# A change to a kernel

A Trainium2 kernel in raw Bass. Each change is traced through the code before it is run; then its result is given, and at the end why.

## The inputs

From the reference program:

~~~python
D_MODEL = 1024
BATCH = 1
SEQ = 512
DEPTH = 2
F32 = jnp.float32
N_MIXERS = 4
N_META = 16
EXPAND = 2
D_INNER = EXPAND * D_MODEL
RMS_EPS = 1e-6
LN_EPS = 1e-5
ROPE_THETA = 10000.0
Q_BLOCK = 128
HY_SHORT = 3
HY_EMB = 33
HY_BANDS = (HY_EMB - 1) // 2
HY_HIDDEN = 64
HY_SHORT_DECAY_PCT = 0.3
HY_LONG_DECAY_PCT = 1.5
HY_DECAY_TARGET = 1e-2
HY_FILTER_EPS = 1e-6
DA_HEAD_DIM = 64
DA_V_DIM = 2 * DA_HEAD_DIM
DA_HEADS = D_INNER // DA_V_DIM
DA_QK = DA_HEADS * 2 * DA_HEAD_DIM
DA_NORM_EPS = 1e-5
GDN_HEAD_DIM = 128
GDN_V_HEADS = D_INNER // GDN_HEAD_DIM
GDN_K_HEADS = GDN_V_HEADS // 2
GDN_QK = GDN_K_HEADS * GDN_HEAD_DIM
GDN_SHORT = 3
GDN_CHUNK = 64
CF_WIDTH = 31
N_A = (DEPTH + 3) // N_MIXERS
N_B = (DEPTH + 2) // N_MIXERS
N_C = (DEPTH + 1) // N_MIXERS
N_D = DEPTH // N_MIXERS
DEPTH_2 = 1
HEAD_DIM = 64
NEG_INF = -1e30
Q_BLOCK_2 = 64
A_HEADS = 8
IDX_HEADS = 8
IDX_DIM = 32
DSA_TOPK_MAX = 256
B_HEADS = 8
B_KV_HEADS = 2
B_GROUP = B_HEADS // B_KV_HEADS
CMP_LEN = 32
def setup_inputs(seed=0):
    out = dict(first_inputs(seed))
    for name, value in second_inputs(seed + 1).items():
        if name != "x":
            out[name + "_2"] = value
    return out
def setup_inputs(seed=0):
    import zlib
    import numpy as np
    out = dict(_drawn_inputs(seed))
    spreads = {}
    factors = {'hy_f_b1': 8.0,
     'hy_f_b2': 6.544,
     'hy_f_b3': 5.294,
     'hy_f_freq': 6.596,
     'da_subln': 3.635,
     'norm_mix_2': 4.785,
     'pe_k_2': 8.0,
     'w1_k_2': 2.672,
     'w2_k_2': 2.895,
     'pe_v_2': 3.696,
     'norm_ffn_2': 2.826,
     'b_group_2': 5.207,
     'b_expert_2': 6.355,
     'norm_final_2': 2.825}
    for name, (base, spread) in spreads.items():
        noise = np.random.default_rng([zlib.crc32(name.encode()), seed]).standard_normal(out[name].shape)
        drawn = base * np.exp(spread * noise) if base else spread * noise
        out[name] = jnp.asarray(drawn.astype(out[name].dtype))
    for name, factor in factors.items():
        out[name] = (out[name] * factor).astype(out[name].dtype)
    return out
~~~

## The kernel

This version passes the check below. Parts that the changes do not touch are left out, as marked.

~~~python
import math
import numpy as np
import concourse.bass as bass
from concourse import mybir
from contextlib import ExitStack
F32 = mybir.dt.float32
F32R = mybir.dt.float32r
I32 = mybir.dt.int32
U32 = mybir.dt.uint32
ALU = mybir.AluOpType
ACT = mybir.ActivationFunctionType
AX = mybir.AxisListType
T = 528
# ... lines 14 to 17 left out
BASE = 16512
# ... lines 19 to 28 left out
class Signals:
    def __init__(self):
        self.handles, self.counts, self.table = {}, {}, {}
    def mark(self, name, *event):
        return self.step(name, event, 1)
    def land(self, name, *event):
        return self.step(name, event, 16)
    def step(self, name, event, by):
# ... lines 37 to 46 left out
    def wait_ge(self, name, *event):
        self.until(name, self.signals.reached(name, event))
# ... lines 49 to 55 left out
    def then_inc(self, handle, by):
        return self
# ... lines 58 to 63 left out
def mm3(e, out, l, r, start, stop):
    e.matmul(out, lhsT=l[0], rhs=r[0], start=start, stop=False)
    e.matmul(out, lhsT=l[0], rhs=r[1], start=False, stop=False)
    return e.matmul(out, lhsT=l[1], rhs=r[0], start=False, stop=stop)
def hi_part(e, hi, src, scale=1.0):
    return e.activation(hi, src, ACT.Copy, bias=0.0, scale=scale)
def lo_part(e, lo, src, hi):
    return e.tensor_tensor(lo, src, hi.bitcast(F32), ALU.subtract)
# ... lines 72 to 75 left out
def act(e, out, in_, func, bias=0.0, scale=1.0, accum=None):
    return e.activation(out, in_, func, bias=bias, scale=scale, accum_out=accum)
# ... lines 78 to 90 left out
def build(nc, stack, I, C, out):
    S = Signals()
    mark, land = S.mark, S.land
    def sb(name, shape, dt, at):
        return nc.alloc_sbuf_tensor_at(name, shape, dt, offset=at, align_bytes=16)
# ... lines 96 to 170 left out
    RING = BASE
# ... lines 172 to 179 left out
    def lo_by(i):
        pool = i % 3 == 0 and i != DAO + 1
        if i == first["w1", "v"]:
            pool = False
        elif first["vgw"] <= i < first["cmp"]:
            pool = i in (first["ki"], first["ka"]) or i > first["gate", "a", 0]
        return ("w.lo.pool", i) if pool else ("w.lo.vec", i)
# ... lines 187 to 274 left out
    at = RING + 8192 * 7
    HN = at
    hn_h, hn_l = (sb(n, [128, 8, T], F32R, HN + 16896 * i) for i, n in enumerate(("hn_h", "hn_l")))
    at += 2 * 16896
    HT = at
# ... lines 280 to 285 left out
    vec = sb("vec", [128, VECN], F32, at + 1536)
    at = (at + 1536 + 4 * VECN + 24 + 31) // 32 * 32
# ... lines 288 to 291 left out
    ps = stack.enter_context(nc.psum_tensor("ps", [128, 8, 512], F32))
    bank = [ps[:, i, :] for i in range(8)]
# ... lines 294 to 302 left out
    col, V, VPLACE = 0, {}, []
# ... lines 304 to 306 left out
        V[name] = vec[:, col:col + n]
# ... lines 308 to 382 left out
            e.tensor_copy(vec[:, 128 * b:128 * b + n], vectors_at(b)).then_inc(*mark("in.vec", "vec"))
# ... lines 384 to 414 left out
    PH = FREE
    vv = sb("vv", [128, 16, T], F32, PH)
    gg = sb("gg", [128, 16, T], F32, PH + 33792)
    PH2 = PH + 67584
# ... lines 419 to 462 left out
    x1 = [sb(f"x1{i}", [128, T], F32, PH2 + 21184 + 2112 * i) for i in range(2)]
    th = [sb(f"th{i}", [128, T], F32, PH2 + 25408 + 2112 * i) for i in range(2)]
    zT, fa, fb = (sb(n, [p, 530], F32, HT + 2128 * i) for i, (n, p) in enumerate((("zT", 33), ("fa", 64), ("fb", 64))))
# ... lines 466 to 478 stand in the diff
            yield hdnS[r, s, 0:265], h[:, s, :]
# ... lines 480 to 505 left out
    def tensor_hyena(e, w):
        for kind, x, step in HY:
            pr = pairs[step % 4]
            pair_free(w, step)
            if kind == "net":
                src = zT if x == 0 else hid0
                w.wait_ge("f")
                if x:
                    w.wait_ge("hy.act", "net", x - 1)
                for i in range(2):
                    t = e.matmul(pr[0:64, i, 0:265], lhsT=fw[x][:], rhs=src[:, 265 * i:265 * i + 265], start=True, stop=True)
                t.then_inc(*mark("hy.pe", "net", x))
                continue
            j, s, h = x
            n = first["hy", j, s]
            wh, wl = parts(n)
            c = slice(128 * h, 128 * h + 128)
            w.wait_ge(*lo_by(n))
# ... lines 524 to 542 left out
        for kind, x, step in HY:
# ... lines 544 to 555 left out
    def scalar_unit(e, w, x, step):
# ... lines 557 to 561 left out
        u, cc = ub[hy_nu[x] % 4], c1[hy_nu[x] % 3]
# ... lines 563 to 568 left out
        if s < 3:
# ... lines 570 to 575 left out
            act(e, halves(cc[:]), src, ACT.Identity, bias=mb[:, q:q + 1],
                scale=V["conv_w1"][:, q:q + 1]).then_inc(*mark("hy.act", "evicted", x))
# ... lines 578 to 586 left out
            e.scalar_tensor_tensor(x, y, -c, x, ALU.mult, ALU.add).then_inc(*mark("vec"))
# ... lines 588 to 593 left out
        for kind, x, step in HY:
# ... lines 595 to 610 left out
    def vector_unit(e, w, x):
        j, s, h = x
        c, q = 2 * j + h, 16 * s + 2 * j + h
        if x == (5, 1, 0):
            w.wait_ge("hy.act", "hdn")
            for (hi, src), (lo, _) in zip(hdn_pieces(slice(0, 64)), hdn_pieces(slice(64, 128))):
                lo_part(e, lo, src, hi).then_inc(*mark("hy.vec", "hdn"))
        lo_weights(e, w, "vec", min(first["hy", j, s] + 1, first["hyo", 0] - 1))
        u, cc = ub[hy_nu[x] % 4], c1[hy_nu[x] % 3]
        w.wait_ge("hy.act", "evicted", x)
        if s == 3:
            e.scalar_tensor_tensor(cc[:], th[h][:], 1.0, cc[:], ALU.add, ALU.mult).then_inc(*mark("hy.vec", "silu", x))
            w.wait_ge("hy.vec", "silu", x)
            e.scalar_tensor_tensor(gg[:, c, :], gg[:, c, :], 0.5, cc[:], ALU.mult, ALU.mult).then_inc(*mark("hy.vec", "done", x))
            return
        e.scalar_tensor_tensor(cc[:], u[:, 0:T], V["conv_w0"][:, q:q + 1], cc[:], ALU.mult,
                               ALU.add).then_inc(*mark("hy.vec", "tap", x))
        w.wait_ge("hy.vec", "tap", x)
        if s == 1 and j:
            w.wait_ge("hy.pool", "vv", (j - 1, 2, h))
        d = {0: gg[:, c, :], 1: x1[h][:], 2: cc[:]}[s]
        e.scalar_tensor_tensor(d, u[:, 2:T + 2], V["conv_w2"][:, q:q + 1], cc[:], ALU.mult,
                               ALU.add).then_inc(*mark("hy.vec", "done", x))
    def gpsimd_hyena(e, w):
# ... lines 635 to 638 left out
        for kind, x, step in HY:
            if kind == "net":
# ... lines 641 to 649 stand in the diff
            if j == 0:
# ... lines 651 to 653 left out
                for d, src in [(zT, C["zT"])] + [(fw[i], I[f"hy_f_w{i + 1}"][0]) for i in range(3)]:
                    e.dma_start(d[:], src).then_inc(*land("f"))
                for i, name in enumerate(("b1", "b2", "b3", "freq")):
# ... lines 657 to 665 stand in the diff
                sync_weights(e, w, min(first["hy", j, s] + 3, last))
    def first_norm_over(w):
        for k in range(8):
            normed(w, k)
    def hyena_over(w):
        w.wait_ge("hy.pool", "vv", (7, 2, 1))
        w.wait_ge("hy.vec", "done", (7, 3, 1))
# ... lines 673 to 704 stand in the diff
    yl = sb("yl", [128, 16, T], F32R, PH + 33792)
    abs0, y_d = sq[0][:, 0:512], sq[0]
    vb = [bank[1], bank[2], bank[3]]
    trans = [(bank[7], bank[6]), (bank[5], bank[4])]
# ... lines 709 to 714 left out
    def twice(x):
# ... lines 716 to 722 stand in the diff
    def of_vT(z, slot):
        if z == 4:
            return [(rest(slot, BOTH), slot)]
        par, f = divmod(z, 2)
        return [(whole(2 * par + slot, f), par ^ slot)]
    def of_fl(z, slot):
        if z == 4:
            return [(rest(slot, EVEN), FL[slot]), (rest(slot, ODD), FL[3 - slot])]
        par, f = divmod(z, 2)
# ... lines 732 to 748 stand in the diff
        for r in range(2):
            e.dma_start(w4r[64 * r:64 * r + 64], I["hy_f_w4"][0].rearrange("k (d c) -> k d c", d=2)[:, :, 256 * c:256 * c + 256]).then_inc(*land("w4", c))
    def sync_conv(e, w):
# ... lines 752 to 764 stand in the diff
            if c < 7:
# ... lines 766 to 769 left out
        w.wait_ge("cv.pe", "freq", 7, 4)
        sync_weights(e, w, n + 2)
    def filters_over(w):
        w.wait_ge("cv.pe", "norm", 7)
        w.wait_ge("cv.act", "abs", 7, 2)
        w.wait_ge("cv.act", "fl", 7, 2)
        w.wait_ge("cv.vec", "fl", 7, 2)
    def vector_w4(e, w, c):
        w.wait_ge("w4", c)
        if c:
            w.wait_ge("cv.act", "w4", c - 1)
            w.wait_ge("cv.pool", "w4", c - 1)
            hp_free(w, c, 0)
# ... lines 783 to 808 stand in the diff
            w.wait_ge("cv.vec", "hp", c - 1, 5)
        for s in range(2):
            out = fbank(c, step)[0:TILE[i], 256 * s:256 * s + 256]
            a = taken(hdnS[:, s, :], i)
            e.matmul(out, lhsT=a, rhs=w4h[:, m, :], start=True, stop=False)
            t = e.matmul(out, lhsT=a, rhs=w4l[:, m, :], start=False, stop=True)
        t.then_inc(*mark("cv.pe", "taps", c, step))
# ... lines 816 to 820 left out
    def vector_filter(e, w, c, step):
        i, m = step // 2, step % 2
        n = TILE[i]
        ab = dec[0:n, i].rearrange("p s c -> p (s c)")
# ... lines 825 to 832 stand in the diff
    def vector_differ(e, w, c, i):
        n = TILE[i]
        w.wait_ge("cv.vec", "hp", c, 2 * i + 1)
        if i == 0:
            w.wait_ge("cv.act", "half", c)
            x, y = hp[0:1, 0, 0:256], hp[0:1, 1, 0:256]
            e.scalar_tensor_tensor(x, x, 0.5, y, ALU.mult, ALU.add).then_inc(*mark("cv.vec", "zero", c))
# ... lines 840 to 845 stand in the diff
        n = TILE[i]
        ab = dec[0:n, i].rearrange("p s c -> p (s c)")
        w.wait_ge("cv.act", "abs", c, i)
        e.tensor_tensor(ab, ab, abs0[0:n], ALU.max).then_inc(*mark("cv.vec", "ab", c, i))
    def scalar_filter(e, w, c, step):
        i, m = step // 2, step % 2
        n = TILE[i]
        w.wait_ge("cv.vec", "hp", c, step)
        if m:
            act(e, dec[0:n, i].rearrange("p s c -> p (s c)"), hp[0:n, 1, :], ACT.Abs).then_inc(*mark("cv.act", "abs", c, i))
            if i == 0:
                y = hp[0:1, 1, 0:256]
                w.wait_ge("cv.act", "abs", c, i)
                act(e, y, y, ACT.Copy, scale=0.5).then_inc(*mark("cv.act", "half", c))
            return
        if i:
            w.wait_ge("cv.vec", "ab", c, i - 1)
        elif c >= 2:
            w.wait_ge("cv.vec", "y0", c - 2, 1)
        elif c:
            w.wait_ge("cv.vec", "ab", c - 1, 2)
        else:
            w.wait_ge("hy.vec", "hdn")
        act(e, abs0[0:n], hp[0:n, 0, :], ACT.Abs).then_inc(*mark("cv.act", "abs0", c, i))
# ... lines 870 to 886 left out
    def gpsimd_fold(e, w, c, h):
# ... lines 888 to 894 left out
        for m, f in enumerate(folds(c, h)):
# ... lines 896 to 898 left out
            e.tensor_copy(again(f), twice(f)).then_inc(*mark("cv.pool", "fold", c, h, m))
    def tensor_turned(e, w, c, h):
        if h == 0 and c:
            for i in range(3):
                w.wait_ge("cv.vec", "vT", c - 1, i)
            w.wait_ge("cv.vec", "norm", c - 1)
# ... lines 905 to 910 stand in the diff
                t = e.transpose(vb[i][0:n, 256 * m + 128 * h:256 * m + 128 * h + 128], taken(folds(c, h)[m], i), ident[:])
        t.then_inc(*mark("cv.pe", "turned", c, h))
    def scalar_turned(e, w, c):
        w.wait_ge("cv.pe", "turned", c, 1)
# ... lines 915 to 921 stand in the diff
    def scalar_sums(e, w, c):
        for i, n in enumerate(TILE):
            w.wait_ge("cv.vec", "sum", c, i)
            if c == 0:
                w.wait_ge("w.done", HEAD)
                w.wait_ge("cv.pool", "zero", "fl")
            hi_part(e, (flh[i] if i < 2 else flx)[0:n], fsum[i][0:n]).then_inc(*mark("cv.act", "fl", c, i))
# ... lines 929 to 940 left out
    def tensor_freq(e, w, c, z, part):
        b = trans[(c + z) % 2][part]
        if c == 0 and z < 2:
            w.wait_ge("cv.vec", "hp", 0, 5)
            if z:
                w.wait_ge("hy.act", "evicted", (7, 3, 1))
        elif z >= 2:
            if part:
                w.wait_ge("cv.act", "hc", c, z - 2)
            else:
                w.wait_ge("cv.vec", "prod", c, z - 2)
        elif c:
            if part:
# ... lines 954 to 968 stand in the diff
# ... lines 969 to 973 left out
        last.then_inc(*mark("cv.pe", "freq" if part else "signal", c, z))
    def scalar_freq(e, w, c, z):
        n = FREQ[z // 2]
        c_, z_ = freq_before(c, z, 2)
        w.wait_ge("cv.pe", "freq", c, z)
        w.wait_ge("wf")
# ... lines 980 to 1012 stand in the diff
        c_, z_ = freq_before(c, z, 2)
        if c_ >= 0:
            w.wait_ge("cv.pool", "Y", c_, z_)
        e.tensor_tensor(r[:, 0, :], prods[0:n, 0, 0, :], prods[0:n, 1, 1, :], ALU.subtract).then_inc(*mark("cv.vec", "re", c, z))
        e.tensor_tensor(r[:, 1, :], prods[0:n, 0, 1, :], prods[0:n, 1, 0, :], ALU.add).then_inc(*mark("cv.vec", "im", c, z))
# ... lines 1018 to 1047 stand in the diff
        w.wait_ge("cv.pe", "back", c, h)
# ... lines 1049 to 1054 left out
            w.wait_ge("cv.vec", "y0", c - 1, 1)
# ... lines 1056 to 1062 stand in the diff
        w.wait_ge("cv.act", "d", c, h)
        y_s = y_of(c, h)
# ... lines 1065 to 1098 stand in the diff
        tensor_filter_end(e, w, 0)
        for c in range(8):
# ... lines 1101 to 1113 left out
            tensor_back_end(e, w, c, 1)
# ... lines 1115 to 1151 stand in the diff
                    scalar_freq(e, w, 0, 0)
# ... lines 1153 to 1169 left out
            scalar_back(e, w, c, 1)
# ... lines 1171 to 1213 stand in the diff
                if c + z == 0:
# ... lines 1215 to 1225 left out
                if c < 7 and z in (1, 3):
# ... lines 1227 to 1233 stand in the diff
                vector_w4(e, w, c + 2)
# ... lines 1235 to 1243 left out
            vector_back(e, w, c, 1)
# ... lines 1245 to 1279 stand in the diff
            for z in range(5):
# ... lines 1281 to 1304 left out
    aside += [[sb(f"aside{i}{x}", [128, 1024], F32R, A + 67584 + 8192 * i + 4096 * j) for j, x in enumerate("hl")] for i in range(2)]
# ... lines 1306 to 1448 left out
    at = A + 32768
# ... lines 1450 to 1480 left out
    aside.append([sb(f"aside2{x}", [128, 2048], F32R, A + 67584 + 8192 * j) for j, x in enumerate("hl")])
# ... lines 1482 to 1710 left out
    def scalar_first(e, w, s, i):
# ... lines 1712 to 1717 left out
        act(e, (QR[0], QR[1], ov)[s][:, sl], first_bank(s, i)[:, 0:half], ACT.Copy,
            scale=0.125 if s == 0 else 1.0).then_inc(*mark("da.act", "unit", 0, s, i))
# ... lines 1720 to 1888 left out
                    e.tensor_tensor(QR[s][:, 0:width], QR[s][:, 0:width], rrb[:, T - width:T], ALU.mult).then_inc(*mark("da.vec", "turned", h, s))
                else:
                    e.tensor_tensor(QR[s][:, 0:width], QR[s][:, 0:width], QS[s][:, 0:width], ALU.add).then_inc(*mark("da.vec", "turned", h, s))
# ... lines 1892 to 1990 left out
    aside.append([sb(f"aside4{x}", [128, 1024], F32R, A + 83968 + 4096 * j) for j, x in enumerate("hl")])
# ... lines 1992 to 2083 left out
                e.tensor_copy(pf[:], pi[:]).then_inc(*mark("vec"))
# ... lines 2085 to 2126 left out
    at = A + 24576
# ... lines 2128 to 2135 left out
    at = A + 29184
    R = [sb(f"R{i}", [128, L], F32, at + 2048 * i) for i in range(2)]
    X = [sb(f"X{i}", [128, L], F32, at + 4096 + 2048 * i) for i in range(2)]
# ... lines 2139 to 2147 left out
    at = B
# ... lines 2149 to 2165 left out
    at = B
# ... lines 2167 to 2188 left out
    ROT = {0: (qi_h[:, 0, :], qi_l[:, 0, :], 2, 1.0, None), 1: (qi_h[:, 1, :], qi_l[:, 1, :], 2, 1.0, None),
# ... lines 2190 to 2259 left out
        hi, lo, tab, scale, _ = ROT[rot]
# ... lines 2261 to 2338 left out
            e.tensor_tensor(craw[:, 0:L], b, rr2[:], ALU.mult).then_inc(*mark("px.vec", "left", x))
        elif x in values_at:
            e.tensor_tensor(vraw[x][:], b, rr2[:], ALU.mult).then_inc(*mark("px.vec", "left", x))
# ... lines 2342 to 2345 left out
            e.scalar_tensor_tensor(r[:], b, ROT[rot][3], rr2[:], ALU.mult, ALU.mult).then_inc(*mark("px.vec", "left", x))
# ... lines 2347 to 2459 left out
        w.wait_ge("dao.vec", "evicted", *tile(k, z if k == 7 else None))
# ... lines 2461 to 2774 left out
        e.tensor_copy(to, of).then_inc(*mark("at.vec", "turned", n))
# ... lines 2776 to 2871 left out
    at = B + 32768
# ... lines 2873 to 2875 left out
    at = A + 38400
# ... lines 2877 to 3268 left out
    at = A
# ... lines 3270 to 3477 left out
        earlier, up_to = scan[1][:, 15:47], scan[1][:, 16:48]
# ... lines 3479 to 3817 left out
        upcoming.update(sync=0, gather=0, scalar=0, vec=0, pool=0, choose=0)
    begin()
    for engine in (sync, scalar, vector, gpsimd, tensor):
        engine(Dry(), Waits(Dry(), S))
    for name in S.counts:
        S.handles[name] = stack.enter_context(nc.semaphore("s_" + name.replace(".", "_")))
    begin()
    with nc.Block() as block:
        block.sync(lambda e: sync(e, Waits(e, S)))
        block.scalar(lambda e: scalar(e, Waits(e, S)))
# ... lines 3828 to 3833 stand in the diff
    w = np.float32(2.0 * math.pi) * np.arange(T, dtype=np.float32)[:, None] / np.float32(T)
    bands = np.linspace(1e-4, 15.0, 16, dtype=np.float32)[None, :]
# ... lines 3836 to 3843 left out
    both = np.zeros((2, 265, E), np.float32)
    both[0] = decay[0:265]
    both[1, 1:264] = decay[527:264:-1]
    dec = np.zeros((8, 128, 3, 2, 256), np.float32)
    mats = np.zeros((128, 6, 2, 266), np.float32)
    tl, lb = np.zeros((128, 4, 256), np.float32), np.zeros((128, 4, 266), np.float32)
    lf = np.zeros((128, 2, 3, 3, 57), np.float32)
# ... lines 3851 to 3857 left out
    wf = np.full((128, 6), 2 / 1056, np.float32)
    wf[:, 5] = np.arange(128) < 9
    wf[0, 0] = 1 / 1056
# ... lines 3861 to 3879 left out
    for a in (0, 17, 32):
        lb[a:a + 9, 0, 0:265], lb[a:a + 9, 2, 0:265] = ce[256:265], se[256:265]
# ... lines 3882 to 3889 stand in the diff
    c["rope"] = np.stack([np.concatenate([cs] * 4), np.concatenate([-sn, sn, -sn, sn])])
    inv32 = (np.float32(10000.0) ** (-np.arange(16, dtype=np.float32) / np.float32(16))).astype(np.float32)
    inv64 = (np.float32(10000.0) ** (-np.arange(32, dtype=np.float32) / np.float32(32))).astype(np.float32)
    one32, one16 = np.ones(32, np.float32), np.ones(16, np.float32)
    c["fr"] = np.stack([np.tile(inv64, 4), np.tile(np.concatenate([-one32, one32]), 2), np.tile(inv32, 8),
                        np.tile(np.concatenate([-one16, one16]), 4)], axis=1).astype(np.float32)
# ... lines 3896 to 3911 left out
def kernel(**inputs):
# ... lines 3913 to 3915 left out
    arrays, I, C = {}, {}, {}
    for name in _USED:
        a = np.ascontiguousarray(inputs[name])
        arrays["in_" + name] = a
        I[name] = nc.dram_tensor("in_" + name, a.shape, mybir.dt.from_np(a.dtype), kind="ExternalInput").ap()
    for name, a in constants().items():
        a = np.ascontiguousarray(a)
        arrays["c_" + name] = a
        C[name] = nc.dram_tensor("c_" + name, a.shape, mybir.dt.from_np(a.dtype), kind="ExternalInput").ap()
# ... lines 3925 to 3928 left out
~~~

## The check

Each version is built for the chip and then run in the instruction-level simulator with its race detector on. The run must end, and the outputs must be finite and agree with the reference within bounds. A version can fail by a data race, a semaphore race, a deadlock, NaN or inf, wrong values, a read of memory that it has not written, or a refusal by the build. The simulator fills memory that was never written with NaN and refuses most reads of bytes that still belong to an earlier tile.

## Change 1, to the kernel above

~~~diff
--- before.py
+++ after.py
@@ -466,13 +466,13 @@
     fw = [sb(f"fw{i}", [p, 64], F32, HT + 6400 + 256 * i) for i, p in enumerate((33, 64, 64))]
     fv = sb("fv", [64, 4], F32, HT + 7168)
     hid0 = sb("hid_", [64, 560], F32, SQ)
-    mraw0 = sb("mraw0", [128, 2, 2, 266], F32, HT)
-    tl_raw = sb("tl_raw", [128, 4, 256], F32, HT + 4256)
-    mraw2 = sb("mraw2", [128, 4, 2, 266], F32, HT + 8352)
+    mats_h, mats_l = ([sb(f"mats_{n}{i}", [128, m, 2, 266], F32R, at + 2128 * m * j) for i, (m, at) in enumerate(((2, HT), (4, HN)))]
+                      for j, n in enumerate("hl"))
+    wf = sb("wf", [128, 6], F32, HT + 16704)
     w4r = sb("w4r", [128, 2, 256], F32, PH2)
     hdnS = sb("hdnS", [128, 2, 311], F32R, PH2 + 2048)
-    def raw_matrix(m):
-        return mraw0[:, m] if m < 2 else mraw2[:, m - 2]
+    def flat(x):
+        return x.rearrange("p a b c -> p (a b c)")
     def hdn_pieces(r):
         h = hid0[:, 0:530].rearrange("p (s t) -> p s t", s=2)
         for s in range(2):
@@ -641,9 +641,16 @@
                 continue
             j, s, h = x
             lo_weights(e, w, "pool", min(first["hy", j, s] + 1, last))
+            if x == (6, 0, 0):
+                w.wait_ge("hy.act", "net", 2)
+                first_norm_over(w)
+                for y, part in zip((mats_h, mats_l), C["mats"]):
+                    e.dma_start(flat(y[0][:]), part[:, 0:1064]).then_inc(*land("mats0"))
             if s == 2:
                 w.wait_ge("hy.vec", "done", x)
                 e.tensor_tensor(vv[:, 2 * j + h, :], c1[hy_nu[x] % 3][:], x1[h][:], ALU.mult).then_inc(*mark("hy.pool", "vv", x))
+                if x == (7, 2, 0):
+                    gpsimd_head(e, w)
     def sync_hyena(e, w):
         last = first["hyo", 0] - 1
         for j in range(8):
@@ -657,9 +664,7 @@
                     e.dma_start(fv[:, i:i + 1], I["hy_f_" + name].rearrange("a p -> p a")).then_inc(*land("f"))
             if j == 5:
                 w.wait_ge("hy.act", "net", 2)
-                e.dma_start(mraw0[:].rearrange("p a b c -> p a (b c)"), C["mats"][:, 0:2]).then_inc(*land("m"))
-                e.dma_start(mraw2[:].rearrange("p a b c -> p a (b c)"), C["mats"][:, 2:6]).then_inc(*land("m"))
-                e.dma_start(tl_raw[:], C["tl"]).then_inc(*land("m"))
+                e.dma_start(wf[:], C["wf"]).then_inc(*land("wf"))
                 first_norm_over(w)
                 sync_w4(e, w, 0)
             for s in (1, 2, 0, 3):
@@ -673,32 +678,27 @@
         w.wait_ge("hy.act", "evicted", (7, 3, 1))
         w.wait_ge("w.done", first["hyo", 0] - 1)
     TILE, FREQ = (128, 128, 41), (128, 128, 57)
-    mats_h = sb("mats_h", [128, 6, 2, 266], F32R, HN)
-    mats_l = sb("mats_l", [128, 6, 2, 266], F32R, HN + 12768)
-    lf = [sb(f"lf{i}", [128, 3, 5, 57], F32R, x) for i, x in enumerate((HN + 25536, PH2 + 25024))]
-    lb_x = sb("lb_x", [128, 4, 266], F32R, HN + 28960)
-    rn = sb("rn", [128, 16], F32, HN + 33216)
-    wf = sb("wf", [128, 6], F32, HN + 33280)
+    lf = [sb(f"lf{i}", [128, 3, 5, 57], F32R, x) for i, x in enumerate((HN + 17024, PH2 + 25024))]
+    lb_x = sb("lb_x", [128, 4, 266], F32R, HN + 20448)
+    rn = sb("rn", [128, 16], F32, HN + 24704)
     fold = [sb("fold0", [128, 311], F32, PH2 + 28448), sb("fold1", [128, 311], F32, RING + 22528)]
     fold_first = [[x[:, 0:311] for x in x1], [x[:, 0:311] for x in ub[2:4]]]
     w4h = sb("w4h", [128, 2, 256], F32R, RING)
     w4l = sb("w4l", [128, 2, 256], F32R, RING + 2048)
-    fsum = [sb(f"fsum{i}", [128, 4, 256], F32, RING + x) for i, x in enumerate((24576, 28672, 40960))]
-    hp = sb("hp", [128, 2, 512], F32, RING + 45056)
-    w4s_first, w4s_next = sb("w4s0", [128, 2, 256], F32, RING + 4096), sb("w4s", [128, 2, 256], F32, RING + 45056)
+    fsum = [sb(f"fsum{i}", [128, 4, 256], F32, RING + x) for i, x in enumerate((8192, 28672, 40960))]
+    hp = sb("hp", [128, 2, 512], F32, RING + 4096)
+    w4s = sb("w4s", [128, 2, 256], F32, RING + 4096)
     dec = sb("dec", [128, 3, 2, 256], F32, RING + 16384)
     flh = [sb(f"fl_h{i}", [128, 4, 256], F32R, RING + x) for i, x in enumerate((49152, 53248))]
     fll = [sb(f"fl_l{i}", [128, 4, 256], F32R, RING + x) for i, x in enumerate((32768, 36864))]
     flx = sb("fl_x", [128, 4, 256], F32R, RING + 12288)
-    vTh = [sb(f"vT_h{i}", [128, 2, 256], F32R, RING + x) for i, x in enumerate((4096, 6144))]
-    vTl = [sb(f"vT_l{i}", [128, 2, 256], F32R, RING + x) for i, x in enumerate((8192, 10240))]
-    vTx = sb("vT_x", [128, 2, 256], F32R, HT + 4352)
-    prods = sb("prods", [128, 2, 2, 256], F32, HT)
-    Y_h = sb("Y_h", [128, 5, 2, 256], F32R, HT + 6400)
+    vTh = [sb(f"vT_h{i}", [128, 2, 256], F32R, RING + x) for i, x in enumerate((45056, 47104))]
+    vTl = [sb(f"vT_l{i}", [128, 2, 256], F32R, RING + x) for i, x in enumerate((24576, 26624))]
+    vTx = sb("vT_x", [128, 2, 256], F32R, HT + 8512)
+    prods = sb("prods", [128, 2, 2, 256], F32, HT + 10560)
+    Y_h = [sb(f"Y_h{i}", [128, 2, 256], F32R, x) for i, x in enumerate((HT + 14656, *(HN + 24832 + 2048 * j for j in range(4))))]
     tl_x = sb("tl_x", [128, 4, 256], F32R, PH2 + 4544)
     Y_l = sb("Y_l", [128, 4, 2, 256], F32R, PH2 + 8640)
-    lf_raw = sb("lf_raw", [128, 2, 3, 3, 57], F32, PH2 + 8640)
-    lb_raw = sb("lb_raw", [128, 4, 266], F32, PH2 + 12752)
     hcs = [sb(f"hc{i}", [128, 2, 256], F32, PH2 + 16832 + 2048 * i) for i in range(2)]
     rr = [sb(f"rr{i}", [128, 2, 256], F32, PH2 + 20928 + 2048 * i) for i in range(2)]
     yh = sb("yh", [128, 16, T], F32R, PH)
@@ -716,7 +716,7 @@
         return x[..., 256:265].unsqueeze(1).broadcast_to([x.shape[0], 2, 9])
     def whole(m, f):
         c = slice(128 * f, 128 * f + 128)
-        return [(mats_h[:, m, i, c], mats_l[:, m, i, c]) for i in range(2)], tl_x[:, m, c]
+        return [(h[:, i, c], l[:, i, c]) for h, l in (matrix(m),) for i in range(2)], tl_x[:, m, c]
     def rest(k, which):
         x = lf[k][:, which]
         return [(x[:, i, :], x[:, 2 + i, :]) for i in range(2)], x[:, 4, :]
@@ -732,17 +732,16 @@
         return [(whole(2 * par + slot, f), FL[2 * par + slot])]
     def y_of(c, h):
         return prods[:].rearrange("p a b c -> p (a b c)")[:, 0:T] if h else sq[1][:]
-    def lo_by_matrix(m):
-        return ("cv.vec", "mats", m) if m < 2 else ("cv.pool", "mats", m)
+    def matrix(m):
+        i, j = (0, m) if m < 2 else (1, m - 2)
+        return mats_h[i][:, j], mats_l[i][:, j]
     def freq_before(c, z, n):
         return divmod(5 * c + z - n, 5)
     HEAD = first["hy", 7, 3]
-    def w4s(c):
-        return w4s_next if c else w4s_first
     def folds(c, h):
         return fold if c else fold_first[h]
     def fbank(c, step):
-        return bank[7] if c == 0 and step % 2 else bank[0]
+        return bank[0 if c else (2, 3, 6, 7, 0, 7)[step]]
     def sync_w4(e, w, c):
         if c:
             w.wait_ge("cv.vec", "w4", c - 1)
@@ -752,13 +751,6 @@
         w.wait_ge(*lo_by(HEAD - 2))
         e.dma_start(dec[:], C["dec"][0]).then_inc(*land("dec", 0))
         sync_w4(e, w, 1)
-        w.wait_ge("w.done", HEAD)
-        e.dma_start(wf[:], C["wf"]).then_inc(*land("wf"))
-        w.wait_ge("cv.pe", "turned", 0, 1)
-        w.wait_ge("cv.vec", "tl")
-        hyena_over(w)
-        e.dma_start(lf_raw[:].rearrange("p a b c d -> p (a b c d)"), C["lf"]).then_inc(*land("left"))
-        e.dma_start(lb_raw[:], C["lb"]).then_inc(*land("left"))
         for c in range(1, 8):
             w.wait_ge("cv.pe", "norm", c - 1)
             e.dma_start(dec[:], C["dec"][c]).then_inc(*land("dec", c))
@@ -783,26 +775,25 @@
             w.wait_ge("cv.act", "abs", c - 1, 2)
         else:
             w.wait_ge(*lo_by(HEAD - 1))
-        s = w4s(c)
-        e.tensor_tensor(s[:, 0, :], w4r[:, 0, :], w4r[:, 1, :], ALU.add).then_inc(*mark("cv.vec", "w4s", c))
-        e.tensor_tensor(s[:, 1, :], w4r[:, 0, :], w4r[:, 1, :], ALU.subtract).then_inc(*mark("cv.vec", "w4", c))
+        e.tensor_tensor(w4s[:, 0, :], w4r[:, 0, :], w4r[:, 1, :], ALU.add).then_inc(*mark("cv.vec", "w4s", c))
+        e.tensor_tensor(w4s[:, 1, :], w4r[:, 0, :], w4r[:, 1, :], ALU.subtract).then_inc(*mark("cv.vec", "w4", c))
     def scalar_w4(e, w, c):
         w.wait_ge("cv.vec", "w4", c)
         if c:
             w.wait_ge("cv.pe", "taps", c - 1, 5)
-        hi_part(e, w4h[:], w4s(c)[:]).then_inc(*mark("cv.act", "w4", c))
+        hi_part(e, w4h[:], w4s[:]).then_inc(*mark("cv.act", "w4", c))
     def gpsimd_w4(e, w, c):
         w.wait_ge("cv.act", "w4", c)
-        lo_part(e, w4l[0:64], w4s(c)[0:64], w4h[0:64]).then_inc(*mark("cv.pool", "w4", c))
+        lo_part(e, w4l[0:64], w4s[0:64], w4h[0:64]).then_inc(*mark("cv.pool", "w4", c))
     def tensor_filter(e, w, c, step):
         i, m = step // 2, step % 2
         w.wait_ge("cv.act", "w4", c)
         w.wait_ge("cv.pool", "w4", c)
         w.wait_ge("hy.vec", "hdn")
-        if c == 0 and step < 2:
-            w.wait_ge("hy.act", "evicted", (7, 0, 1 - step))
-        elif c == 0:
-            w.wait_ge("cv.vec", "hp", c, step - 2)
+        if c == 0:
+            w.wait_ge("hy.act", "evicted", ((7, 2, 0), (7, 0, 0), (7, 0, 1))[i])
+            if step == 5:
+                w.wait_ge("cv.vec", "hp", 0, 3)
         elif step:
             w.wait_ge("cv.vec", "hp", c, step - 1)
         else:
@@ -825,8 +816,6 @@
         w.wait_ge("cv.pe", "taps", c, step)
         w.wait_ge("dec", c)
         hp_free(w, c, i)
-        if c == 0:
-            w.wait_ge("w.done", HEAD - 1)
         if m:
             w.wait_ge("cv.act", "abs0", c, i)
         e.tensor_tensor(hp[0:n, m, :], fbank(c, step)[0:n, :], ab, ALU.mult).then_inc(*mark("cv.vec", "hp", c, step))
@@ -840,6 +829,8 @@
             w.wait_ge("cv.vec", "zero", c)
         if c:
             w.wait_ge("cv.vec", "fl", c - 1, i)
+        else:
+            w.wait_ge(*(lo_by(HEAD) if i == 0 else ("w.done", HEAD - 1)))
         for z, op in ((0, ALU.add), (2, ALU.subtract)):
             e.tensor_tensor(fsum[i][0:n, z:z + 2, :], hp[0:n, :, 0:256], hp[0:n, :, 256:512], op).then_inc(*mark("cv.vec", "sum", c, i))
     def vector_larger(e, w, c, i):
@@ -905,6 +896,8 @@
         if c == 0:
             w.wait_ge("hy.act", "evicted", (7, 0, 1))
             w.wait_ge("hy.act", "evicted", (7, 3, 0))
+            for step in (0, 1):
+                w.wait_ge("cv.vec", "hp", 0, step)
         for m in range(2):
             w.wait_ge("cv.pool", "fold", c, h, m)
             for i, n in enumerate(TILE):
@@ -915,7 +908,7 @@
         if c:
             w.wait_ge("cv.pe", "freq", c - 1, 4)
         else:
-            w.wait_ge("cv.pool", "w4", 0)
+            w.wait_ge("w.done", HEAD - 1)
             w.wait_ge("cv.pool", "zero", "vT")
         for i, n in enumerate(TILE):
             hi_part(e, (vTh[i] if i < 2 else vTx)[0:n], vb[i][0:n, :].rearrange("p (m c) -> p m c", m=2)).then_inc(*mark("cv.act", "vT", c, i))
@@ -954,15 +947,12 @@
                 w.wait_ge("cv.act", "d", c - 1, z)
             else:
                 w.wait_ge("cv.vec", "y0", c - 1, z)
-        if z == 4:
-            w.wait_ge("cv.vec", "lf")
-        else:
-            w.wait_ge("cv.vec", "tl")
+        w.wait_ge("left" if z == 4 else "tl")
         name = "fl" if part else "vT"
         h, l, x = (flh, fll, flx) if part else (vTh, vTl, vTx)
         for slot in range(2):
             if z < 4:
-                w.wait_ge(*lo_by_matrix(2 * (z // 2) + slot))
+                w.wait_ge(f"mats{z // 2}")
             out = b[0:FREQ[z // 2], 256 * slot:256 * slot + 256]
             terms = of_fl(z, slot) if part else of_vT(z, slot)
             for t, ((tiles, left_), kind) in enumerate(terms):
@@ -980,33 +970,28 @@
         if c_ >= 0:
             w.wait_ge("cv.vec", "prod", c_, z_)
         else:
-            w.wait_ge("cv.vec", "lb")
-        act(e, hcs[(c + z) % 2][0:n].rearrange("p a b -> p (a b)"), trans[(c + z) % 2][1][0:n, :], ACT.Copy, scale=wf[0:n, z:z + 1]).then_inc(*mark("cv.act", "hc", c, z))
+            w.wait_ge("hy.vec", "done", (7, 3, z))
+        act(e, hcs[(c + z + 1) % 2][0:n].rearrange("p a b -> p (a b)"), trans[(c + z) % 2][1][0:n, :], ACT.Copy, scale=wf[0:n, z:z + 1]).then_inc(*mark("cv.act", "hc", c, z))
     def scalar_product(e, w, c, z):
         n = FREQ[z // 2]
         w.wait_ge("cv.vec", "im", c, z)
         if c:
             w.wait_ge("cv.pe", "back", c - 1, 1)
+        elif z == 4:
+            w.wait_ge("cv.pool", "zero", "Y")
         else:
-            w.wait_ge("cv.vec", "tl")
-            if z < 4:
-                w.wait_ge("cv.pool", "mats", (2, 3, 3, 4)[z])
-            else:
-                w.wait_ge("cv.pool", "zero", "Y")
-        hi_part(e, Y_h[0:n, z], rr[(c + z) % 2][0:n]).then_inc(*mark("cv.act", "Y", c, z))
+            w.wait_ge("w.done", HEAD)
+        hi_part(e, Y_h[z][0:n], rr[(c + z) % 2][0:n]).then_inc(*mark("cv.act", "Y", c, z))
     def vector_freq(e, w, c, z):
         n = FREQ[z // 2]
-        H, X = hcs[(c + z) % 2][0:n], trans[(c + z) % 2][0][0:n, :].rearrange("p (a b) -> p a b", a=2)
+        H, X = hcs[(c + z + 1) % 2][0:n], trans[(c + z) % 2][0][0:n, :].rearrange("p (a b) -> p a b", a=2)
         r = rr[(c + z) % 2][0:n]
         w.wait_ge("cv.act", "hc", c, z)
         c_, z_ = freq_before(c, z, 1)
         if c and z == 0:
-            w.wait_ge("cv.pool", "yl", c - 1, 1)
+            w.wait_ge("cv.vec", "skip", c - 1, 1)
         elif c_ >= 0:
             w.wait_ge("cv.vec", "im", c_, z_)
-        else:
-            w.wait_ge("cv.vec", "mats", 1)
-            w.wait_ge("cv.vec", "tl")
         e.tensor_tensor(prods[0:n], X.unsqueeze(2).broadcast_to([n, 2, 2, 256]), H.unsqueeze(1).broadcast_to([n, 2, 2, 256]),
                         ALU.mult).then_inc(*mark("cv.vec", "prod", c, z))
         w.wait_ge("cv.vec", "prod", c, z)
@@ -1018,30 +1003,27 @@
     def gpsimd_freq(e, w, c, z):
         w.wait_ge("cv.act", "Y", c, z)
         if z < 4:
-            if c == 0:
-                w.wait_ge("cv.vec", "lf")
-                w.wait_ge("cv.vec", "lb")
-            lo_part(e, Y_l[:, z], rr[(c + z) % 2][:], Y_h[:, z]).then_inc(*mark("cv.pool", "Y", c, z))
+            lo_part(e, Y_l[:, z], rr[(c + z) % 2][:], Y_h[z][:]).then_inc(*mark("cv.pool", "Y", c, z))
         else:
-            lo_part(e, Y_h[0:17, 4], rr[(c + z) % 2][0:17], Y_h[0:17, 4]).then_inc(*mark("cv.pool", "Y", c, z))
+            lo_part(e, Y_h[4][0:17], rr[(c + z) % 2][0:17], Y_h[4][0:17]).then_inc(*mark("cv.pool", "Y", c, z))
     def tensor_back(e, w, c, h):
         bs, bd = trans[(c + 1 + h) % 2]
         cc = slice(128 * h, 128 * h + 128)
         w.wait_ge("cv.vec", "prod", c, 3 + h)
         w.wait_ge("cv.act", "hc", c, 3 + h)
-        w.wait_ge("cv.pool", "mats", 5)
+        w.wait_ge("mats2")
         for z in range(4):
             par, f = divmod(z, 2)
             w.wait_ge("cv.pool", "Y", c, z)
             for b, slot, m in ((bs, par, (0, 5)[par]), (bd, 1 - par, (1, 4)[par])):
-                mm3(e, b[:, 0:266], (Y_h[:, z, slot, cc], Y_l[:, z, slot, cc]), (mats_h[:, m, f, :], mats_l[:, m, f, :]), z == 0, False)
+                mm3(e, b[:, 0:266], (Y_h[z][:, slot, cc], Y_l[:, z, slot, cc]), [x[:, f, :] for x in matrix(m)], z == 0, False)
     def tensor_back_end(e, w, c, h):
         bs, bd = trans[(c + 1 + h) % 2]
         cc = slice(128 * h, 128 * h + 128)
         w.wait_ge("cv.pool", "Y", c, 4)
-        w.wait_ge("cv.vec", "lb")
+        w.wait_ge("left")
         for b, slot, k, stop in ((bs, 0, 0, False), (bs, 1, 1, True), (bd, 1, 2, False), (bd, 0, 3, True)):
-            t = e.matmul(b[:, 0:266], lhsT=Y_h[:, 4, slot, cc], rhs=lb_x[:, k, :], start=False, stop=stop)
+            t = e.matmul(b[:, 0:266], lhsT=Y_h[4][:, slot, cc], rhs=lb_x[:, k, :], start=False, stop=stop)
         t.then_inc(*mark("cv.pe", "back", c, h))
     def scalar_back(e, w, c, h):
         bd = trans[(c + 1 + h) % 2][1]
@@ -1056,7 +1038,7 @@
         act(e, y_d[:, 0:266], bd[:, 0:266], ACT.Copy, scale=rn[:, 2 * c + h:2 * c + h + 1]).then_inc(*mark("cv.act", "d", c, h))
     def scalar_out(e, w, c, h):
         w.wait_ge("cv.vec" if c == 7 else "cv.pool", "y", c, h)
-        hi_part(e, yh[:, 2 * c + h, :], y_of(c, h)).then_inc(*mark("cv.act", "y", c, h))
+        hi_part(e, yh[:, 2 * c + h, :], gg[:, 2 * c + h, :]).then_inc(*mark("cv.act", "y", c, h))
     def vector_back(e, w, c, h):
         bs = trans[(c + 1 + h) % 2][0]
         r = rn[:, 2 * c + h:2 * c + h + 1]
@@ -1065,34 +1047,31 @@
         if h:
             w.wait_ge("cv.vec", "im", c, 4)
         elif c:
-            w.wait_ge("cv.pool", "yl", c - 1, 0)
+            w.wait_ge("cv.vec", "skip", c - 1, 0)
         e.scalar_tensor_tensor(y_s[:, 0:265], bs[:, 0:265], r, y_d[:, 0:265], ALU.mult, ALU.add).then_inc(*mark("cv.vec", "y00", c, h))
         e.scalar_tensor_tensor(y_s[:, 265:528], bs[:, 263:0:-1], r, y_d[:, 263:0:-1], ALU.mult, ALU.subtract).then_inc(*mark("cv.vec", "y0", c, h))
     def vector_skip(e, w, c, h):
         ch = 2 * c + h
-        y_s = y_of(c, h)
+        v, g = vv[:, ch, :], gg[:, ch, :]
         w.wait_ge("cv.vec", "y0", c, h)
-        e.scalar_tensor_tensor(y_s, vv[:, ch, :], V["skip"][:, ch:ch + 1], y_s, ALU.mult, ALU.add).then_inc(*mark("cv.vec", "skip", c, h))
+        e.scalar_tensor_tensor(v, v, V["skip"][:, ch:ch + 1], y_of(c, h), ALU.mult, ALU.add).then_inc(*mark("cv.vec", "skip", c, h))
         if c == 7:
             w.wait_ge("cv.vec", "skip", c, h)
-            e.tensor_tensor(y_s, y_s, gg[:, ch, :], ALU.mult).then_inc(*mark("cv.vec", "y", c, h))
+            e.tensor_tensor(g, g, v, ALU.mult).then_inc(*mark("cv.vec", "y", c, h))
     def gpsimd_back(e, w, c, h):
         ch = 2 * c + h
-        y_s = y_of(c, h)
+        g = gg[:, ch, :]
         if c < 7:
             w.wait_ge("cv.vec", "skip", c, h)
-            e.tensor_tensor(y_s, y_s, gg[:, ch, :], ALU.mult).then_inc(*mark("cv.pool", "y", c, h))
+            e.tensor_tensor(g, g, vv[:, ch, :], ALU.mult).then_inc(*mark("cv.pool", "y", c, h))
         w.wait_ge("cv.act", "y", c, h)
-        lo_part(e, yl[:, ch, :], y_s, yh[:, ch, :]).then_inc(*mark("cv.pool", "yl", c, h))
+        lo_part(e, yl[:, ch, :], g, yh[:, ch, :]).then_inc(*mark("cv.pool", "yl", c, h))
     def tensor_head(e, w, x, k):
-        if x[:2] != (7, 3):
-            return
-        steps = {(0, 4): 0, (0, 6): 1, (1, 0): 2, (1, 2): 3, (1, 4): 4, (1, 6): 5}
-        turns = {(1, 3): 0, (1, 7): 1}
-        if (x[2], k) in steps:
-            tensor_filter(e, w, 0, steps[x[2], k])
-        elif (x[2], k) in turns:
-            tensor_turned(e, w, 0, turns[x[2], k])
+        taps = {(7, 0, 1): (2, 4), (7, 3, 0): (2, 4), (7, 3, 1): (1, 3)}
+        if x in taps and k in taps[x]:
+            tensor_filter(e, w, 0, 2 * list(taps).index(x) + taps[x].index(k))
+        elif x == (7, 3, 1) and k in (4, 6):
+            tensor_turned(e, w, 0, k // 2 - 2)
     def tensor_conv(e, w):
         tensor_freq(e, w, 0, 0, 0)
         tensor_freq(e, w, 0, 1, 0)
@@ -1115,37 +1094,22 @@
             if c < 7:
                 tensor_filter_end(e, w, c + 1)
     def scalar_head(e, w, x):
-        if x == (7, 0, 0):
+        if x == (7, 2, 0):
             scalar_w4(e, w, 0)
+        elif x == (7, 0, 0):
+            scalar_filter(e, w, 0, 0)
+            scalar_filter(e, w, 0, 1)
         elif x == (7, 0, 1):
-            scalar_filter(e, w, 0, 0)
-            w.wait_ge("m")
-            w.wait_ge("hy.vec", "done", (7, 0, 1))
-            hi_part(e, tl_x[:], tl_raw[:]).then_inc(*mark("cv.act", "tl"))
-            scalar_filter(e, w, 0, 1)
+            scalar_filter(e, w, 0, 2)
+            scalar_filter(e, w, 0, 3)
         elif x == (7, 3, 0):
-            for step in range(2, 6):
-                scalar_filter(e, w, 0, step)
+            scalar_filter(e, w, 0, 4)
+            scalar_filter(e, w, 0, 5)
             scalar_turned(e, w, 0)
     def scalar_conv(e, w):
-        def matrix(m):
-            w.wait_ge("w.done", HEAD)
-            hi_part(e, mats_h[:, m], raw_matrix(m)).then_inc(*mark("cv.act", "mats", m))
-        matrix(0)
-        matrix(1)
         scalar_unit(e, w, (7, 3, 1), hy_step[7, 3, 1])
         scalar_sums(e, w, 0)
-        matrix(2)
-        matrix(3)
         scalar_w4(e, w, 1)
-        matrix(4)
-        matrix(5)
-        w.wait_ge("left")
-        hyena_over(w)
-        for k in range(2):
-            hi_part(e, lf[k][:, :, 0:2], lf_raw[:, k, :, 0:2]).then_inc(*mark("cv.act", "lf"))
-            hi_part(e, lf[k][:, :, 4], lf_raw[:, k, :, 2]).then_inc(*mark("cv.act", "lf"))
-        hi_part(e, lb_x[:], lb_raw[:]).then_inc(*mark("cv.act", "lb"))
         for c in range(8):
             for z in range(5):
                 if c + z == 0:
@@ -1171,43 +1135,29 @@
             scalar_out(e, w, c, 0)
             scalar_out(e, w, c, 1)
     def vector_head(e, w, x):
-        if x == (7, 0, 0):
+        if x == (7, 2, 0):
             vector_w4(e, w, 0)
-        elif x == (7, 0, 1):
+        elif x == (7, 0, 0):
             vector_filter(e, w, 0, 0)
             vector_filter(e, w, 0, 1)
-            w.wait_ge("cv.act", "tl")
-            lo_part(e, tl_x[32:41], tl_raw[32:41], tl_x[32:41]).then_inc(*mark("cv.vec", "tl"))
             vector_differ(e, w, 0, 0)
-        elif x == (7, 3, 0):
+        elif x == (7, 0, 1):
+            vector_larger(e, w, 0, 0)
             vector_filter(e, w, 0, 2)
-            vector_larger(e, w, 0, 0)
             vector_filter(e, w, 0, 3)
             vector_differ(e, w, 0, 1)
+        elif x == (7, 3, 0):
+            vector_larger(e, w, 0, 1)
             vector_filter(e, w, 0, 4)
-            vector_larger(e, w, 0, 1)
             vector_filter(e, w, 0, 5)
             vector_turned(e, w, 0)
             vector_differ(e, w, 0, 2)
             vector_larger(e, w, 0, 2)
     def vector_conv(e, w):
-        def matrix(m):
-            w.wait_ge("cv.act", "mats", m)
-            lo_part(e, mats_l[:, m], raw_matrix(m), mats_h[:, m]).then_inc(*mark("cv.vec", "mats", m))
-        matrix(0)
-        matrix(1)
         for i in range(3):
             vector_sums(e, w, 0, i)
+        vector_unit(e, w, (7, 3, 1))
         vector_w4(e, w, 1)
-        vector_unit(e, w, (7, 3, 1))
-        hyena_over(w)
-        w.wait_ge("cv.act", "lf")
-        for k in range(2):
-            lo_part(e, lf[k][:, :, 2:4], lf_raw[:, k, :, 0:2], lf[k][:, :, 0:2]).then_inc(*mark("cv.vec", "lf"))
-            x = lf[k][32:41, :, 4]
-            lo_part(e, x, lf_raw[32:41, k, :, 2], x).then_inc(*mark("cv.vec", "lf"))
-        w.wait_ge("cv.act", "lb")
-        lo_part(e, lb_x[32:49], lb_raw[32:49], lb_x[32:49]).then_inc(*mark("cv.vec", "lb"))
         for c in range(8):
             n = c + 1
             for z in range(5):
@@ -1227,7 +1177,8 @@
                     vector_larger(e, w, n, z // 2)
                 elif c == 0 and z == 0:
                     vector_filter_end(e, w, 0)
-                elif c == 7 and z == 3:
+                elif c == 7 and z == 4:
+                    w.wait_ge("cv.pe", "freq", 7, 4)
                     filters_over(w)
                     lo_weights(e, w, "vec", first["hyo", 0])
             if c < 6:
@@ -1245,35 +1196,35 @@
             vector_skip(e, w, c, 1)
             if c < 7:
                 vector_filter_end(e, w, n)
+    def gpsimd_head(e, w):
+        w.wait_ge(*lo_by(HEAD - 1))
+        e.memset(w4l[:].bitcast(F32), 0.0).then_inc(*mark("cv.pool", "zero", "w4"))
+        w.wait_ge("cv.pool", "zero", "w4")
+        gpsimd_w4(e, w, 0)
     def gpsimd_conv(e, w):
-        def matrix(m):
-            w.wait_ge("cv.act", "mats", m)
-            lo_part(e, mats_l[:, m], raw_matrix(m), mats_h[:, m]).then_inc(*mark("cv.pool", "mats", m))
         w.wait_ge("hy.pool", "vv", (7, 2, 1))
         w.wait_ge("hy.vec", "done", (7, 2, 1))
         w.wait_ge(*lo_by(HEAD - 2))
         for f in (*fold_first[0], *fold_first[1], fold[1]):
             e.memset(f[:, 274:288], 0.0).then_inc(*mark("cv.pool", "pads"))
         w.wait_ge("cv.pool", "pads")
-        w.wait_ge(*lo_by(HEAD - 1))
-        nil = fold[1][:, 274:275]
-        e.tensor_copy(w4l[:].rearrange("p a b -> p (a b)"), nil.broadcast_to([128, 512])).then_inc(*mark("cv.pool", "zero", "w4"))
-        w.wait_ge("cv.pool", "zero", "w4")
-        gpsimd_w4(e, w, 0)
         gpsimd_fold(e, w, 0, 0)
         gpsimd_fold(e, w, 0, 1)
-        w.wait_ge("cv.vec", "tl")
+        e.memset(vTx[:].bitcast(F32), 0.0).then_inc(*mark("cv.pool", "zero", "vT"))
         w.wait_ge(*lo_by(HEAD))
-        e.tensor_copy(vTx[:].rearrange("p a b -> p (a b)"), nil.broadcast_to([128, 512])).then_inc(*mark("cv.pool", "zero", "vT"))
-        e.tensor_copy(flx[:].rearrange("p a b -> p (a b)"), nil.broadcast_to([128, 1024])).then_inc(*mark("cv.pool", "zero", "fl"))
-        matrix(2)
-        matrix(3)
+        e.memset(flx[:].bitcast(F32), 0.0).then_inc(*mark("cv.pool", "zero", "fl"))
+        w.wait_ge("hy.vec", "done", (7, 0, 1))
+        e.dma_start(tl_x[:], C["tl"]).then_inc(*land("tl"))
+        w.wait_ge("w.done", HEAD)
+        for i in range(1, 3):
+            for y, part in zip((mats_h, mats_l), C["mats"]):
+                e.dma_start(flat(y[1][:, 2 * i - 2:2 * i]), part[:, 1064 * i:1064 * i + 1064]).then_inc(*land(f"mats{i}"))
+        e.dma_start(flat(lf[0][:]), C["lf"][0]).then_inc(*land("left"))
+        e.dma_start(lb_x[:], C["lb"]).then_inc(*land("left"))
         gpsimd_w4(e, w, 1)
-        matrix(4)
-        matrix(5)
-        w.wait_ge("cv.pool", "mats", 5)
-        e.tensor_copy(Y_h[:, 4].rearrange("p a b -> p (a b)"), nil.broadcast_to([128, 512])).then_inc(*mark("cv.pool", "zero", "Y"))
         hyena_over(w)
+        e.dma_start(flat(lf[1][:]), C["lf"][1]).then_inc(*land("left"))
+        e.memset(Y_h[4][:].bitcast(F32), 0.0).then_inc(*mark("cv.pool", "zero", "Y"))
         e.memset(fold[0][:, 274:288], 0.0).then_inc(*mark("cv.pool", "pads"))
         w.own("cv.pool")
         for c in range(8):
@@ -3828,6 +3779,12 @@
         block.vector(lambda e: vector(e, Waits(e, S)))
         block.gpsimd(lambda e: gpsimd(e, Waits(e, S)))
         block.tensor(lambda e: tensor(e, Waits(e, S)))
+def high_low(x):
+    def short(v):
+        u = np.ascontiguousarray(v, np.float32).view(np.uint32)
+        return ((u + np.uint32(0x7FF) + ((u >> np.uint32(12)) & np.uint32(1))) & np.uint32(0xFFFFF000)).view(np.float32)
+    high = short(x)
+    return high, short(x - high)
 def constants():
     c = {}
     t = np.linspace(0.0, 1.0, T, dtype=np.float32)[:, None]
@@ -3882,8 +3839,15 @@
         wf[a + 8, 4] = 1 / 1056
     for a in (9, 41, 49):
         lb[a:a + 8, 1, 0:265], lb[a:a + 8, 3, 0:265] = so.T[256:264], -co.T[256:264]
-    c["dec"], c["mats"], c["wf"] = dec, mats.reshape(128, 6, 532), wf
-    c["tl"], c["lb"], c["lf"] = tl, lb, lf.reshape(128, 1026)
+    c["dec"], c["mats"], c["wf"] = dec, np.stack(high_low(mats.reshape(128, 3192))), wf
+    for x, r in ((tl, slice(32, 41)), (lb, slice(32, 49))):
+        h, l = high_low(x)
+        h[r] = l[r]
+        c["tl" if x is tl else "lb"] = h
+    h, l = high_low(lf)
+    left = np.concatenate([h[:, :, :, 0:2], l[:, :, :, 0:2], h[:, :, :, 2:3]], axis=3)
+    left[32:41, :, :, 4] = l[32:41, :, :, 2]
+    c["lf"] = np.ascontiguousarray(left.transpose(1, 0, 2, 3, 4)).reshape(2, 128, 855)
     inv = (np.float32(10000.0) ** (-np.arange(0, 64, 2, dtype=np.float32) / np.float32(64))).astype(np.float32)
     ang = np.arange(T, dtype=np.float32)[:, None] * inv[None, :]
     cs, sn = np.cos(ang).T.astype(np.float32), np.sin(ang).T.astype(np.float32)
~~~

### Trace

1. Hunks in order.
   - Buffers: `mats_h/l` split between HT and HN, `wf` at HT+16704, raw copies dropped, `flat` added.
   - `gpsimd_hyena`: DMAs of `mats0` at (6,0,0), `gpsimd_head` at (7,2,0).
   - `sync_hyena`: raw loads replaced by `wf`.
   - Ring map: `hp` and `w4s` at RING+4096, `fsum[0]` at RING+8192, `vTh` at 45056, `vTl` at 24576. `vTx`, `prods` and `Y_h` move.
   - `fbank` for c=0: banks (2,3,6,7,0,7). `matrix(m)` added, `sync_conv` loads removed.
   - `tensor_filter` waits changed, `vector_differ` gets waits, `tensor_turned` waits `hp` 0 and 1, `scalar_turned` waits `w.done` HEAD-1.
   - `tensor_freq`/`tensor_back` wait on DMA semaphores, `hcs` parity swapped, skip result goes into `vv`, product into `gg`.
   - Head schedules on tensor, scalar, vector and gpsimd move earlier. Constants are split on the host.

2. Space. One matrix is 2·266·4 = 2128 bytes. Pair h is HT..HT+4256, pair l ends at HT+8512. `vTx` ends at 10560, `prods` at 14656, `Y_h[0]` at 16704, `wf` at 16728; the old `mraw2` reached HT+16864. In HN, four matrices twice end at 17024, `lf[0]` at 20444, `lb_x` at 24704, `rn` at 24768, and `Y_h[1..4]` run 24832..33024, below 33792. No overlap.

3. Are the float32r DMAs legal? The Trainium skill's DMA page says a float32r destination always casts and that casting needs the GpSimd queue. All such loads are `e.dma_start` in gpsimd functions, so the engine suits. Shapes: `part[:, 0:1064]` against 2·2·266 = 1064; `lf` is 3·5·57 = 855. In `zip((mats_h, mats_l), C["mats"])` the two-item tuple ends first.

4. Host values. `left` is high 0:2, low 0:2, high 2, with rows 32:41 of slot 4 from low, as the removed `lf` code built it. `tl` rows 32:41 and `lb` rows 32:49 take low, as before. Equal.

5. Does `mats0` overwrite the net's buffers? It waits `"net", 2` and `first_norm_over`, the waits that the old sync loads of HT had or stronger. `mats1`, `mats2`, `lf[0]` and `lb_x` follow `w.done` HEAD in HN. `lf[1]` follows `hyena_over`. `tl_x` follows `done` (7,0,1), the old condition.

6. Ring. Old waits show slot 0 free after `lo_by(HEAD - 1)`, slot 1 after `lo_by(HEAD)`, slots 3 and 5 after `w.done` HEAD-1. `fsum[0]` in slot 1 waits `lo_by(HEAD)`. `fsum[1]` and `fsum[2]` wait `w.done` HEAD-1. `vTh` in slot 5 waits it too. `hp` overlays `w4s`, but `vector_filter` waits for taps, and `tensor_filter` waits both `w4` readers. Ordered.

7. Back half. `skip` writes `vv`, then pool (or vector at c=7) multiplies into `gg`; the following writes of `sq[1]` and `prods` wait `skip` of c-1. `hcs` for z=0 and 1 wait `done` (7,3,z).

8. Which banks belong to which unit? The old `tensor_filter` waited evicted (7,0,1) for bank 0 and (7,0,0) for bank 7. `tensor_freq` waits (7,3,1) before `trans[1]`, banks 5 and 4. `tensor_turned` waits (7,0,1) and (7,3,0) before banks 1, 2, 3. With `pr = pairs[step % 4]` and two banks per pair, the last four units own {6,7}, {0,1}, {2,3}, {4,5}. So (7,3,0) owns banks 2 and 3, and its predecessor four steps back is (7,2,0).

9. Now `fbank(0, 0)` is bank 2 and `fbank(0, 1)` is bank 3. `taps` puts both inside unit (7,0,1), at k=2 and k=4, after waiting evicted (7,2,0). That closes the write against the earlier eviction. The next user of both banks is unit (7,3,0), whose hyena matmuls come right after k=7 of (7,0,1). Does anything hold them until VectorE has read the taps in `e.tensor_tensor(hp[0:n, m, :], fbank(c, step)[0:n, :], ab, ALU.mult)`?

10. The unit calls `pair_free(w, step)`, unchanged; its body is left out. By the ring of four it needs evicted (7,2,0), which precedes the taps. It also waits `lo_by(HEAD)`. Could this follow `hp` 0,1? `lo_weights(... first["hy", j, s] + 1 ...)` reaches HEAD at the start of `vector_unit` (7,0,0). Is `vector_head` before that unit? The old head at (7,0,1) waited `cv.act` tl, which waited `done` (7,0,1), so a head before its unit would have deadlocked. The head is after the unit, so the low part is done before `vector_filter(0, 0)`. A pool low part at (7,0,0) is no later relative to these reads.

11. Do the printed `hp` waits help? `w.wait_ge("cv.vec", "hp", 0, step)` for steps 0 and 1 stands in `tensor_turned`, at k=4 of (7,3,1), after all of (7,3,0). The filter at (7,3,0), k=2, waits only evicted (7,0,0), and its own `hp` wait is for step 5. Act does see `hp` 0,1 before evicting (7,0,1), but the first wait on that eviction is at (7,3,1), k=1. No printed wait orders the reads of banks 2 and 3 before the matmuls of (7,3,0).

12. The consequence is a TensorE write against a VectorE read in one bank and quadrant. The skill's PSUM page says that hardware does not arbitrate this and raises a collision. `vector_filter(0, 1)` also waits for `abs0`, which delays its read towards the unit's start.

13. Other places. `tensor_filter` step 5 on bank 7 waits `hp` 0,3; step 4 on bank 0 waits evicted (7,0,1). `tensor_back` waits `mats2`, the earlier two having been waited on that queue. Memsets through `.bitcast(F32)` feed float32r matmuls; the skill does not say whether a builder check objects. For deadlock: pool `w4` 1 needs act, which needs vector `w4` 1 after unit (7,3,1); PE reaches that unit using folds pool issued earlier. No cycle.

14. The forecast is a data race on PSUM banks 2 and 3: unit (7,3,0) writes them with no printed order after the vector reads of taps 0 and 1. The remaining doubt is the unseen body of `pair_free` and the unseen lines of the unit. The memset form is a smaller doubt.

Verdict before the run: it fails with a data race (chance of passing: 36 in 100).

### Result

The version failed with a data race.

~~~text
PsumBankConflict: PSUM bank conflict (core 0): PE WRITE(ps) and the earlier DVE READ(ps) both use PSUM bank 2, partitions 0-31, and nothing orders them: the earlier instruction is DVE instruction #209 and engine PE is only synchronized with DVE instructions through #206.
Prior Instruction I-4838 : DVE TensorTensor wait:S[s_dec]>=16 out=[dt.float32@hp_119_set:[[1024, 128], [1, 512]]] in=[dt.float32@ps_set+1024:[[4096, 128], [1, 512]], dt.float32@dec_121_set:[[1536, 128], [1, 512]]] op=AluOpType.mult  update:S[s_cv_vec]++1
Current Instruction I-13179 :  PE Matmult wait:S[s_w_lo_vec]>=21 out=[dt.float32@ps_set+1024:[[4096, 128], [1, 264]]] in=[dt.float32r@hn_h_57_set:[[4224, 128], [1, 264]], dt.float32r@whi1_54_set:[[2048, 128], [1, 128]]] start_tensor_calc=True stop_tensor_calc=False tile_size=(128, 128) tile_position=(0, 0) 
~~~

## Trying a fix

Steps 9 to 12 found this fault. PE instruction I-13179 is the first matmul of unit (7, 3, 0) on bank 2; DVE I-4838 (#209) reads tap 0 there, while PE has seen only #206. Bank 3 needs tap 1 too, so the wait belongs before the unit's first matmul.

~~~diff
--- before.py
+++ after.py
@@ -522,4 +522,7 @@
             c = slice(128 * h, 128 * h + 128)
             w.wait_ge(*lo_by(n))
+            if x == (7, 3, 0):
+                for tap in (0, 1):
+                    w.wait_ge("cv.vec", "hp", 0, tap)
             for k in range(8):
                 normed(w, k)
~~~

Both reads now precede every matmul of unit (7, 3, 0). They depend on taps already issued in (7, 0, 1) and on act's abs0, not on (7, 3, 0), so no cycle forms. The other taps in banks 6, 7 and 0 already have waits on their hp events before reuse. The remaining risk is a hidden fault in the moved buffers or DMA loads, which the early stop left untested. Chance of passing: 80 in 100.

The patched version failed with a data race.

~~~text
RaceCondition: Single-core race (core 0)
WRITE(whi0_53) without proper synchronization with prior op READ(vT_l0_129) which is PE instruction #5074, but this WRITE is only synchronized with PE instructions through #5065.
Prior Instruction I-15452 :  PE Matmult out=[dt.float32@ps_set+3840:[[4096, 128], [1, 256]]] in=[dt.float32r@vT_l0_129_set:[[512, 128], [1, 256]], dt.float32r@mats_h1_102_set+660:[[2128, 128], [1, 128]]] start_tensor_calc=False stop_tensor_calc=False tile_size=(128, 128) tile_position=(0, 0) 
Current Instruction I-2027 : ACT Activation wait:S[s_w_raw2]>=176 out=[dt.float32r@whi0_53_set:[[2048, 128], [1, 2048]]] in=[dt.float32@wraw2_52_set:[[2048, 128], [1, 2048]], 0, 1, 0] func=ActivationFunctionType.Copy  update:S[s_w_hi]++1
~~~

### A second try, on top of the first

The first fault is gone; another one that it hid shows. ACT I-2027 writes `whi0`, which overlaps `vT_l0` in RING slot 3, with PE seen through #5065. PE #5074 reads `vT_l0` for c 7, z 3, slot 1: +660 in `mats_h1` is matrix 3, f 1. The change moved `vTl` from 8192 to 24576, where `fsum[0]` had stood. `filters_over` covers the sums, not `vTl`. Only the vector caller gained a wait on `freq` 7, 4; the ACT call is left out, so whether a wait inside `filters_over` would be safe there is not shown. The two buffers therefore swap places: slot 1's reload likely follows the printed wait in `sync_conv`. `fsum[0]` then needs `w.done` HEAD - 1. `vTh` in slot 5 has the vector wait.

~~~diff
--- before.py
+++ after.py
@@ -689,5 +689,5 @@
     w4h = sb("w4h", [128, 2, 256], F32R, RING)
     w4l = sb("w4l", [128, 2, 256], F32R, RING + 2048)
-    fsum = [sb(f"fsum{i}", [128, 4, 256], F32, RING + x) for i, x in enumerate((8192, 28672, 40960))]
+    fsum = [sb(f"fsum{i}", [128, 4, 256], F32, RING + x) for i, x in enumerate((24576, 28672, 40960))]
     hp = sb("hp", [128, 2, 512], F32, RING + 4096)
     w4s = sb("w4s", [128, 2, 256], F32, RING + 4096)
@@ -697,5 +697,5 @@
     flx = sb("fl_x", [128, 4, 256], F32R, RING + 12288)
     vTh = [sb(f"vT_h{i}", [128, 2, 256], F32R, RING + x) for i, x in enumerate((45056, 47104))]
-    vTl = [sb(f"vT_l{i}", [128, 2, 256], F32R, RING + x) for i, x in enumerate((24576, 26624))]
+    vTl = [sb(f"vT_l{i}", [128, 2, 256], F32R, RING + x) for i, x in enumerate((8192, 10240))]
     vTx = sb("vT_x", [128, 2, 256], F32R, HT + 8512)
     prods = sb("prods", [128, 2, 2, 256], F32, HT + 10560)
@@ -834,5 +834,5 @@
             w.wait_ge("cv.vec", "fl", c - 1, i)
         else:
-            w.wait_ge(*(lo_by(HEAD) if i == 0 else ("w.done", HEAD - 1)))
+            w.wait_ge("w.done", HEAD - 1)
         for z, op in ((0, ALU.add), (2, ALU.subtract)):
             e.tensor_tensor(fsum[i][0:n, z:z + 2, :], hp[0:n, :, 0:256], hp[0:n, :, 256:512], op).then_inc(*mark("cv.vec", "sum", c, i))
~~~

Slot 3 then holds only sums when ACT reloads `whi0`, as before the change. Both buffers take 4096 bytes, so 8192 to 12288 and 24576 to 28672 stay disjoint from their neighbours. The first `vTl` write follows PE's transposes, which follow the `lo_by(HEAD)` wait of unit (7, 3, 0). The `w.done` wait needs only the end of unit (7, 0, 1), which waits for no VectorE event after taps 0 and 1, so no cycle arises. A further hidden fault after the convolution is the main risk. Chance of passing: 77 in 100.

The patched version passed the check.

The pass confirms the patch as a whole. Both edits cure: one adds an order for banks 2 and 3, the other takes `vTl` out of the bytes that ACT reloads as `whi0`. That unit (7, 3, 0) may now wait for two taps, and `vTl` and `fsum[0]` lose their new places. The tap 0 wait is redundant beside tap 1, as are the `hp` waits in `tensor_turned`. That slot 1 reloads late was a guess, and where ACT calls `filters_over` is not printed. It was not run on a chip.

## Why change 1 failed

The rule of the first fault comes from the PSUM page of the Trainium skill: two engines on one bank and quadrant must be ordered. A chip does not arbitrate; an overlap raises `PSUM_COLLISION` and corrupts the read, and an early write replaces the taps. Before the change the first taps used banks 0 and 7. Their reads finished under the `hp` waits of later steps and of `tensor_freq`, and no unit after them wrote those banks.

The second fault is one of reuse. A buffer laid over a ring slot must be finished before the slot's next owner writes, so the wait of that next writer must cover its last reader. `filters_over` waits for the readers of the filter sums, and `vTl` is read later, by the signal matmuls of `tensor_freq`. Before the change `vTl` stood at RING+8192 and `fsum[0]` at RING+24576, so the writer of slot 3 met only sums there. On a chip an early write would put weights under matmuls that still read `vTl`.

The trace in hindsight. Steps 9 and 11 decided the first fault, with the bank ownership of step 8. Steps 8 and 10 inferred `pairs` and the body of `pair_free` from left-out lines; the first result settles that neither supplies the order, and its coverage through #206 bears out step 10.

Step 6 checks that the ring slots are free when they are first written. It does not check their reuse after the convolution, so its "Ordered" is too wide: the second run found a race at that end of slot 3, and the patched version changes that placement. The space sums of step 2 recount: `lf[0]` ends at 17024 + 3420 = 20444, `Y_h` at 24832 + 8192 = 33024.

The float32r memset doubt of step 13 also closes: the build produced a program with those lines, and the patched version keeps them.

To carry over. When a change sends an early result to a PSUM bank of a rotating pool, find the pool's next writer of that bank and check that it is ordered after the new reader, directly or through other waits, since its usual wait covers only the pool's previous eviction. When it moves a buffer within a reused ring, check the end of its life too: the slot's next writer must be ordered after every reader of the buffer.
